# A change to a kernel

A Trainium2 kernel in Tile. Each change is traced through the code before it is run; then its result is given, and at the end why.

## The reference

~~~python
import math
import jax, jax.numpy as jnp
from jax import lax
import numpy as np
D_MODEL = 1024
BATCH = 1
SEQ = 1024
DEPTH = 2
CHUNK = 64
N_A = DEPTH // 2
N_B = DEPTH - N_A
GMLP_BLOCK = 128
GATE_DIM = 2 * D_MODEL
A_GROUPS = 8
A_GROUP_DIM = GATE_DIM // A_GROUPS
B_HEADS = 8
QK_NOPE = 128
QK_ROPE = 64
V_HEAD = 128
Q_LORA = 384
KV_LORA = 256
ROPE_THETA = 10000.0
Q_BLOCK = 128
D_FF = 4 * D_MODEL
EPS = 1e-6
kernel_name = "yoco_gmlp_mla_sqrelu_trunk"
def rmsnorm(x, g):
    xf = x.astype(jnp.float32)
    y = xf * lax.rsqrt(jnp.mean(xf * xf, axis=-1, keepdims=True) + EPS)
    return (y * g.astype(jnp.float32)).astype(x.dtype)
def layernorm(x, g, b):
    xf = x.astype(jnp.float32)
    mu = jnp.mean(xf, axis=-1, keepdims=True)
    var = jnp.mean(jnp.square(xf - mu), axis=-1, keepdims=True)
    y = (xf - mu) * lax.rsqrt(var + EPS)
    return (y * g.astype(jnp.float32) + b.astype(jnp.float32)).astype(x.dtype)
def rope_angles(positions):
    inv_freq = ROPE_THETA ** (-jnp.arange(0, QK_ROPE, 2, dtype=jnp.float32) / QK_ROPE)
    return positions.astype(jnp.float32)[..., None] * inv_freq
def apply_rope(x, ang):
    xf = x.astype(jnp.float32)
    x1, x2 = jnp.split(xf, 2, axis=-1)
    c, s = jnp.cos(ang), jnp.sin(ang)
    return jnp.concatenate([x1 * c - x2 * s, x2 * c + x1 * s], axis=-1).astype(x.dtype)
def chunk_mask(q_idx, k_idx):
    return (k_idx[None, :] // CHUNK) <= (q_idx[:, None] // CHUNK)
def gmlp_mixer(hn, w_in, ln_g, ln_b, w_s, b_s, w_out):
    B, S, _ = hn.shape
    z = jax.nn.gelu(hn @ w_in, approximate=False)
    u, v = jnp.split(z, 2, axis=-1)
    v = layernorm(v, ln_g, ln_b)
    nb = S // GMLP_BLOCK
    vb = v.reshape(B, nb, GMLP_BLOCK, A_GROUPS, A_GROUP_DIM)
    idx = jnp.arange(GMLP_BLOCK)
    ws = jnp.where(chunk_mask(idx, idx)[None], w_s, jnp.zeros_like(w_s))
    sv = jnp.einsum('gij,bnjgc->bnigc', ws, vb) + b_s.T[None, None, :, :, None]
    return (u * sv.reshape(B, S, GATE_DIM)) @ w_out
def shared_latent_kv(h, positions, src_g, w_kv_a, kv_a_g, w_kv_b):
    B, S, _ = h.shape
    hn = rmsnorm(h, src_g)
    ckv = hn @ w_kv_a
    c_kv, k_pe = ckv[..., :KV_LORA], ckv[..., KV_LORA:]
    c_kv = rmsnorm(c_kv, kv_a_g)
    kv = (c_kv @ w_kv_b).reshape(B, S, B_HEADS, QK_NOPE + V_HEAD)
    k_nope, v = kv[..., :QK_NOPE], kv[..., QK_NOPE:]
    k_pe = apply_rope(k_pe, rope_angles(positions))
    return k_nope, k_pe, v
def chunk_causal_mla_attention(q_nope, q_pe, k_nope, k_pe, v):
    B, S, H, _ = q_nope.shape
    nb = S // Q_BLOCK
    qn = q_nope.reshape(B, nb, Q_BLOCK, H, QK_NOPE).transpose(1, 0, 2, 3, 4)
    qp = q_pe.reshape(B, nb, Q_BLOCK, H, QK_ROPE).transpose(1, 0, 2, 3, 4)
    k_idx = jnp.arange(S)
    scale = (QK_NOPE + QK_ROPE) ** -0.5
    def one_block(args):
        qn_b, qp_b, i = args
        s = (jnp.einsum('bqhd,bkhd->bhqk', qn_b, k_nope).astype(jnp.float32)
             + jnp.einsum('bqhd,bkd->bhqk', qp_b, k_pe).astype(jnp.float32)) * scale
        q_idx = i * Q_BLOCK + jnp.arange(Q_BLOCK)
        s = jnp.where(chunk_mask(q_idx, k_idx)[None, None], s, jnp.finfo(jnp.float32).min)
        p = jax.nn.softmax(s, axis=-1).astype(v.dtype)
        return jnp.einsum('bhqk,bkhd->bqhd', p, v)
    out = lax.map(one_block, (qn, qp, jnp.arange(nb)))
    return out.transpose(1, 0, 2, 3, 4).reshape(B, S, H, V_HEAD)
def mla_mixer(hn, kv, positions, w_q_a, q_g, w_q_b, w_o):
    B, S, _ = hn.shape
    k_nope, k_pe, v = kv
    cq = rmsnorm(hn @ w_q_a, q_g)
    q = (cq @ w_q_b).reshape(B, S, B_HEADS, QK_NOPE + QK_ROPE)
    q_nope = q[..., :QK_NOPE]
    q_pe = apply_rope(q[..., QK_NOPE:], rope_angles(positions)[:, :, None, :])
    o = chunk_causal_mla_attention(q_nope, q_pe, k_nope, k_pe, v)
    return o.reshape(B, S, B_HEADS * V_HEAD) @ w_o
def sq_relu_mlp(hn, w1, w2):
    return jnp.square(jax.nn.relu(hn @ w1)) @ w2
def setup_inputs(seed: int = 0) -> dict:
    key = jax.random.key(seed)
    ks = jax.random.split(key, 24)
    def nrm(k, shape, fan_in, mult=1.0):
        return jax.random.normal(k, shape, jnp.float32) * (mult * fan_in ** -0.5)
    def gain(k, shape):
        return 1.0 + 0.05 * jax.random.normal(k, shape, jnp.float32)
    x = jax.random.normal(ks[0], (BATCH, SEQ, D_MODEL), jnp.float32)
    offset = jax.random.randint(ks[1], (BATCH, 1), 0, 4096, dtype=jnp.int32)
    positions = offset + jnp.arange(SEQ, dtype=jnp.int32)[None, :]
    return {
        "x": x,
        "positions": positions,
        "norm_mix_g": gain(ks[2], (DEPTH, D_MODEL)),
        "norm_mlp_g": gain(ks[3], (DEPTH, D_MODEL)),
        "a_w_in": nrm(ks[4], (N_A, D_MODEL, 2 * GATE_DIM), D_MODEL),
        "a_ln_v_g": gain(ks[5], (N_A, GATE_DIM)),
        "a_ln_v_b": 0.02 * jax.random.normal(ks[6], (N_A, GATE_DIM), jnp.float32),
        "a_w_s": nrm(ks[7], (N_A, A_GROUPS, GMLP_BLOCK, GMLP_BLOCK), GMLP_BLOCK, 0.5),
        "a_b_s": 1.0 + 0.1 * jax.random.normal(ks[8], (N_A, A_GROUPS, GMLP_BLOCK), jnp.float32),
        "a_w_out": nrm(ks[9], (N_A, GATE_DIM, D_MODEL), GATE_DIM),
        "b_w_q_a": nrm(ks[10], (N_B, D_MODEL, Q_LORA), D_MODEL),
        "b_q_norm_g": gain(ks[11], (N_B, Q_LORA)),
        "b_w_q_b": nrm(ks[12], (N_B, Q_LORA, B_HEADS * (QK_NOPE + QK_ROPE)), Q_LORA),
        "b_w_o": nrm(ks[13], (N_B, B_HEADS * V_HEAD, D_MODEL), B_HEADS * V_HEAD),
        "kv_src_norm_g": gain(ks[14], (D_MODEL,)),
        "kv_w_a": nrm(ks[15], (D_MODEL, KV_LORA + QK_ROPE), D_MODEL),
        "kv_a_norm_g": gain(ks[16], (KV_LORA,)),
        "kv_w_b": nrm(ks[17], (KV_LORA, B_HEADS * (QK_NOPE + V_HEAD)), KV_LORA),
        "mlp_w1": nrm(ks[18], (DEPTH, D_MODEL, D_FF), D_MODEL),
        "mlp_w2": nrm(ks[19], (DEPTH, D_FF, D_MODEL), D_FF, 0.5),
        "final_norm_g": gain(ks[20], (D_MODEL,)),
    }
def reference(x, positions, norm_mix_g, norm_mlp_g, a_w_in, a_ln_v_g, a_ln_v_b, a_w_s,
              a_b_s, a_w_out, b_w_q_a, b_q_norm_g, b_w_q_b, b_w_o, kv_src_norm_g, kv_w_a,
              kv_a_norm_g, kv_w_b, mlp_w1, mlp_w2, final_norm_g):
    h = x
    kv = None
    for l in range(DEPTH):
        hn = rmsnorm(h, norm_mix_g[l])
        if l < N_A:
            h = h + gmlp_mixer(hn, a_w_in[l], a_ln_v_g[l], a_ln_v_b[l], a_w_s[l],
                               a_b_s[l], a_w_out[l])
        else:
            j = l - N_A
            h = h + mla_mixer(hn, kv, positions, b_w_q_a[j], b_q_norm_g[j], b_w_q_b[j], b_w_o[j])
        h = h + sq_relu_mlp(rmsnorm(h, norm_mlp_g[l]), mlp_w1[l], mlp_w2[l])
        if l == N_A - 1:
            kv = shared_latent_kv(h, positions, kv_src_norm_g, kv_w_a, kv_a_norm_g, kv_w_b)
    return rmsnorm(h, final_norm_g)
_drawn_inputs = setup_inputs
def setup_inputs(seed=0):
    import zlib
    import numpy as np
    out = dict(_drawn_inputs(seed))
    spreads = {}
    factors = {'a_ln_v_g': 4.544,
     'a_ln_v_b': 8.0,
     'b_q_norm_g': 8.0,
     'kv_src_norm_g': 5.178,
     'kv_a_norm_g': 5.189}
    for name, (base, spread) in spreads.items():
        noise = np.random.default_rng([zlib.crc32(name.encode()), seed]).standard_normal(out[name].shape)
        drawn = base * np.exp(spread * noise) if base else spread * noise
        out[name] = __import__('jax').numpy.asarray(drawn.astype(out[name].dtype))
    for name, factor in factors.items():
        out[name] = (out[name] * factor).astype(out[name].dtype)
    return out
~~~

## The kernel

This version passes the check below. Parts that the changes do not touch are left out, as marked.

~~~python
import math
from contextlib import ExitStack
import concourse.bass as bass
import concourse.tile as tile
from concourse import mybir
from concourse.masks import make_identity
from concourse._compat import with_exitstack
F32 = mybir.dt.float32
F32R = mybir.dt.float32r
I32 = mybir.dt.int32
BF16 = mybir.dt.bfloat16
AF = mybir.ActivationFunctionType
# ... lines 13 to 16 left out
P = 128
S = 1024
D = 1024
NT = S // P
NK = D // P
GATE = 2 * D
GROUPS = 8
BLK = 128
H = 8
DN = 128
DR = 64
DV = 128
QL = 384
KVL = 256
# ... lines 31 to 38 left out
N_ST = 4
# ... lines 40 to 46 left out
    for _ in range(n):
# ... lines 48 to 54 left out
def trunk_kernel(ctx: ExitStack, tc: tile.TileContext, ins, out):
    nc = tc.nc
    cpool = ctx.enter_context(tc.tile_pool(name="cpool", bufs=1))
# ... lines 58 to 60 left out
    stp = ctx.enter_context(tc.tile_pool(name="stp", bufs=N_ST))
    t2p = ctx.enter_context(tc.tile_pool(name="t2p", bufs=N_T2))
    dpool = ctx.enter_context(tc.tile_pool(name="dpool", bufs=1, space=DRAM))
    psp = ctx.enter_context(tc.tile_pool(name="psp", bufs=8, space=PSUM))
    uid = [0]
    def nm(s):
        uid[0] += 1
        return f"{s}{uid[0]}"
    def slot(shape, dt, name):
        return act.tile(shape, dt, tag="s", name=nm(name))
    def wslot(shape, dt, name):
        return wp.tile(shape, dt, tag="w", name=nm(name))
    def t2(shape, name, dt=F32):
        return t2p.tile(shape, dt, tag="t2", name=nm(name))
    def ps(name):
        return psp.tile([P, 512], F32, tag="ps", name=nm(name))
    def flat(ap):
        return ap.rearrange("p a b -> p (a b)")
# ... lines 79 to 87 left out
    rows = [
# ... lines 89 to 117 left out
    def gain(name, k):
        c = gcol[name] + k
        return gT[:, c:c + 1]
    def rsqrt(dst, src, mult, n):
        xx = cpool.tile([P, 8], F32, tag="rs_x", bufs=2, name=nm("rsx"))[:, :n]
        ii = cpool.tile([P, 8], I32, tag="rs_i", bufs=2, name=nm("rsi"))[:, :n]
        aa = cpool.tile([P, 8], F32, tag="rs_a", bufs=2, name=nm("rsa"))[:, :n]
        yy = cpool.tile([P, 8], F32, tag="rs_y", bufs=2, name=nm("rsy"))[:, :n]
        nc.vector.tensor_scalar(xx, src, mult, EPS, op0=ALU.mult, op1=ALU.add)
        nc.vector.tensor_scalar(ii, xx.bitcast(I32), 1, None, op0=ALU.logical_shift_right)
        nc.vector.tensor_scalar(yy.bitcast(I32), ii, -1.0, float(0x5F3759DF), op0=ALU.mult, op1=ALU.add)
        for it in range(3):
            nc.vector.scalar_tensor_tensor(aa, yy, -0.5, xx, op0=ALU.mult, op1=ALU.mult)
            nc.vector.tensor_tensor(aa, aa, yy, op=ALU.mult)
            nc.vector.scalar_tensor_tensor(dst if it == 2 else yy, aa, 1.5, yy, op0=ALU.add, op1=ALU.mult)
    def tok_sums(ssq, j, name):
        p = ps(name)
        for t in range(4):
            nc.tensor.matmul(p[:, t:t + 1], lhsT=ssq[:, (4 * j + t) * P:(4 * j + t + 1) * P], rhs=ones[:, 0:1],
                             start=True, stop=True)
        return p[:, 0:4]
    def bcast_rows(dst, col, j):
        pp = ps("bcp")
        for t in range(4):
            dg = cpool.tile([P, P], F32, tag="dg", bufs=2, name=nm("dg"))
# ... lines 143 to 151 stand in the diff
    PASSES = ((0, 0), (0, 1), (1, 0))
    def quarter(raw):
        q = []
        for p in range(4):
            x = slot([P, 2, 512], F32R, "xq")
            split(x[:, 0], x[:, 1], raw[p // 2][:, p % 2])
            q.append(x)
        return q
    def tsum(dst, a, b, op, engines=None):
        for x, y, z, e in zip(dst, a, b, engines or (nc.vector, nc.vector)):
            e.tensor_tensor(flat(x), flat(y), flat(z), op=op)
# ... lines 163 to 172 left out
    def load_rows(src, k_par, csl, pool=None):
        shape = [P, 4, csl.stop - csl.start]
        r = slot(shape, F32, "wr") if pool == "s" else wrp.tile(shape, F32, tag="wr", name=nm("wr"))
        nc.sync.dma_start(r, src[k_par][:, :, csl])
        return r
    def by_parity(w):
        return w.rearrange("(p i q) c -> i q p c", i=2, q=P)
    TENG = (nc.vector, nc.gpsimd)
    class Resident:
        def __init__(self, raw, flip):
            self.raw, self.flip = raw, flip
            self.B, self.X = None, {}
        def __getitem__(self, n):
            f, raw = self.flip, self.raw
            if n not in self.X:
# ... lines 188 to 192 left out
                B = self.B
# ... lines 194 to 205 left out
    def pair_block(X, R, finish):
        lo, hi = slice(0, P), slice(P, 2 * P)
# ... lines 208 to 210 left out
        S1 = stp.tile([P, 4, P], F32, tag="st", name=nm("S1"))
        nc.gpsimd.tensor_tensor(S1, A21, A22, op=ALU.add)
        S2 = stp.tile([P, 4, P], F32, tag="st", name=nm("S2"))
# ... lines 214 to 240 left out
    h_d = [scratch(1, f"h_d{i}")[0] for i in range(4)]
    y_d = [scratch(4, f"y_d{i}") for i in range(2)]
    g_d = scratch(2, "g_d")
    o_d = scratch(1, "o_d")
    NF = DR // 2
    cosT = cpool.tile([P, NT, NF], F32, name="cosT")
    sinT = cpool.tile([P, NT, NF], F32, name="sinT")
    def rope_tables():
        import numpy as np
        pos = t2([NT, 2, P], "pos")
        pos_i = pos[:, 0].bitcast(I32)
        nc.sync.dma_start(pos_i, ins["positions"].rearrange("o (t p) -> (o t) p", p=P))
        nc.vector.tensor_copy(pos[:, 1], pos_i)
        pps = ps("pps")
        nc.tensor.transpose(pps[:, :NT], pos[:, 1], ident[:NT, :NT])
        posT = cpool.tile([P, NT], F32, name="posT")
# ... lines 257 to 270 stand in the diff
        pieces = _inv_2pi_pieces(5)
        first = True
        for a, ps_ in ((hi, pieces[:5]), (lo, pieces[:4])):
            for c in ps_:
                nc.vector.tensor_scalar(it[:, 0], a, c, None, op0=ALU.mult)
                nc.vector.scalar_tensor_tensor(acc if first else f, a, c, it[:, 0], op0=ALU.mult, op1=ALU.subtract)
# ... lines 277 to 301 stand in the diff
    raw0 = {}
    def x_half(j, xt):
        for i in range(2):
            raw0[i, j] = [slot([P, 2, 512], F32, "xr") for _ in range(2)]
            for pp in range(2):
                for p2 in range(2):
                    k = 2 * (2 * pp + p2) + i
                    pt = ps("xtp")
# ... lines 310 to 348 left out
    v_d = dpool.tile([GROUPS, 2, P, 4, 256], F32, name="v_d")
    stats = cpool.tile([P, NT, GROUPS, 6], F32, name="stats")
    for g2 in range(GROUPS // 2):
        R = R_v if g2 == 0 else {(m, a): v_rows(g2, m, a) for a, m in ((0, 0), (1, 0), (0, 1), (1, 1))}
        def tok_prod(o, src, xq, first):
            w = [wslot([P, 4, 256], F32R, "wv") for _ in range(2)]
            split(w[0], w[1], src)
            for t in range(4):
                oo = o[t // 2][:, (t % 2) * 256:(t % 2 + 1) * 256]
                for p in range(4):
                    for ip, (wi, xi) in enumerate(((0, 0), (1, 0), (0, 1))):
                        nc.tensor.matmul(oo, lhsT=xq[p][:, xi, t * P:(t + 1) * P], rhs=w[wi][:, p, :],
                                         start=first and t % 2 == 0 and p == 0 and ip == 0,
                                         stop=p == 3 and ip == 2, skip_group_check=True)
        def bank(ap):
            return ap.rearrange("p (a b) -> p a b", b=256)
        def v_out(V, m, j, psum=None):
            for t in range(4):
# ... lines 367 to 373 stand in the diff
        for q in range(2):
            nc.scalar.copy(V11[:, 2 * q:2 * q + 2], bank(a[q]))
        b = [ps("vb") for _ in range(2)]
        tok_prod(b, R[0, 1], X0[2], True)
        for q in range(2):
            nc.vector.tensor_tensor(V11[:, 2 * q:2 * q + 2], bank(b[q]), V11[:, 2 * q:2 * q + 2], op=ALU.add)
        v_out(V11, 0, 0)
        S1 = wslot([P, 4, 256], F32, "vS1")
        nc.gpsimd.tensor_tensor(S1, R[1, 0], R[1, 1], op=ALU.add)
# ... lines 383 to 387 left out
        nc.gpsimd.tensor_tensor(S1, S1, R[0, 0], op=ALU.subtract)
# ... lines 389 to 392 left out
        nc.gpsimd.tensor_tensor(R[0, 0], R[0, 0], R[1, 0], op=ALU.subtract)
# ... lines 394 to 399 left out
        nc.gpsimd.tensor_tensor(S1, R[0, 1], S1, op=ALU.subtract)
# ... lines 401 to 413 left out
    def spatial(g):
# ... lines 415 to 420 left out
        wsT = cpool.tile([P, 2, P], F32R, tag="wsT", bufs=2, name=nm("wsT"))
# ... lines 422 to 424 left out
        B2 = cpool.tile([P, 2, P], F32, tag="B2", bufs=2, name=nm("B2"))
# ... lines 426 to 430 left out
    for g in range(GROUPS):
        R = [in_rows(a, slice(g * 256, (g + 1) * 256)) for a in range(2)]
        wsT, B2 = spat.pop(0)
        if g + 1 < GROUPS:
            spat.append(spatial(g + 1))
        V = []
        for j in range(2):
            v = slot([P, 4, 256], F32, "V")
            nc.sync.dma_start(v, v_d[g, j])
            for t in range(4):
                nc.vector.tensor_scalar(v[:, t, :], v[:, t, :], mv[:, 4 * j + t, 0:1], rstd[:, 4 * j + t:4 * j + t + 1],
                                        op0=ALU.subtract, op1=ALU.mult)
            V.append(v)
        def gate(m, j, u, in_psum):
            sl = slice(j * 512, (j + 1) * 512)
            if in_psum:
                src, u = u, t2([P, 512], "u")
                nc.vector.tensor_tensor(u, src, rbc[:, sl], op=ALU.mult)
            else:
# ... lines 450 to 472 stand in the diff
            while waiting:
                after(*waiting.pop(0))
        for ch in range(nch):
            wk = by_parity(wsrc[ch * 1024:(ch + 1) * 1024])
            B, R = {}, []
            def loadB(i, j):
                B[i, j] = []
                for pp in range(2):
                    r = slot([P, 2, 512], F32, "yr")
# ... lines 482 to 488 stand in the diff
                load_acc(0, 0)
            loadR(1)
            loadB(*((1, 0) if order[1] == 2 else (0, 1)))
# ... lines 492 to 503 stand in the diff
                x = acc[i, j][m // 2][:, m % 2]
                flush()
                if last and ch == nch - 1:
                    hn = t2([P, 512], "hn")
                    nc.vector.tensor_tensor(hn, src, x, op=ALU.add)
                    if hnext is not None:
                        nc.scalar.dma_start(hnext[i, j, m // 2][:, m % 2], hn)
                    waiting.append((i, j, m, hn, x))
                else:
# ... lines 513 to 525 stand in the diff
                    if n == 5:
                        S1 = stp.tile([P, 4, P], F32, tag="st", name=nm("S1"))
                        nc.gpsimd.tensor_tensor(S1, A21, A22, op=ALU.add)
                        nc.gpsimd.tensor_tensor(A21, A11, A21, op=ALU.subtract)
                        nc.gpsimd.tensor_tensor(A11, S1, A11, op=ALU.subtract)
                    elif n == 3:
                        nc.gpsimd.tensor_tensor(A12, A12, A11, op=ALU.subtract)
# ... lines 533 to 541 left out
                        put(0, 1, m, o, False)
                    elif n == 6:
                        put(0, 1, m, o, False)
                    elif n == 7:
                        put(1, 1, m, o, True)
                    elif n == 4:
# ... lines 548 to 555 stand in the diff
            nc.scalar.activation(ssq[:, sl], hn, AF.Square)
        else:
            sq = t2([P, 512], "sq")
            nc.scalar.activation(sq, hn, AF.Square)
            nc.gpsimd.tensor_tensor(ssq[:, sl], ssq[:, sl], sq, op=ALU.add)
    def collector(gname):
        ssq = cpool.tile([P, S], F32, tag="ssq", name=nm("ssq"))
        order = {}
        def after(i, j, p, hn, x):
            if gname is None:
                nc.scalar.copy(x, hn)
            else:
                nc.scalar.mul(x, hn, gain(gname, 2 * p + i))
            first = order.setdefault(j, (i, p))
# ... lines 570 to 577 stand in the diff
        rb = cpool.tile([P, S], F32, tag="rbc", name=nm("rbc"))
# ... lines 579 to 584 stand in the diff
                    for q in range(2):
                        rq = r2[:, 4 * q:4 * q + 4]
                        nc.vector.tensor_scalar(rq, tok_sums(ssq, q, "tsum"), 1.0 / D, EPS, op0=ALU.mult, op1=ALU.add)
                        nc.vector.reciprocal(rq, rq)
                        bcast_rows(rb, r2, q)
# ... lines 590 to 603 stand in the diff
            self.wt = []
            for k in range(NK):
                r = t2([P, cols], tag + "wr")
                nc.sync.dma_start(r, wsrc[k * P:(k + 1) * P, :])
                w = {"wr": lambda: wrp.tile([P, 2, cols], F32R, tag="wr", name=nm("wl")),
                     "w": lambda: wslot([P, 2, cols], F32R, "wl"),
                     "s": lambda: slot([P, 2, cols], F32R, "wl")}[place[k]]()
                split_gain(w[:, 0], w[:, 1], r, gain(gname, k))
                self.wt.append(w)
            self.ss = cpool.tile([P, NT], F32, name=tag + "ss")
# ... lines 614 to 620 stand in the diff
                if tt % 2 == 0:
                    self.raw[t // 2] = slot([P, 2, cols], F32, self.tag + "raw")
                o = ps("lps")[:, :cols]
                for k in range(NK):
                    for ip, (wi, xi) in enumerate(((0, 0), (1, 0), (0, 1))):
# ... lines 626 to 642 stand in the diff
                    nc.tensor.transpose(pt[:, t * P:(t + 1) * P], self.raw[tb // 2][:, tb % 2, k * P:(k + 1) * P], ident)
                self.T[k][j] = x = slot([P, 2, 512], F32R, self.tag + "T")
                split_gain(x[:, 0], x[:, 1], pt, gain(self.gn, k))
    kpe = []
    def rope_key(raw, j):
        kr = t2([P, 4, 1, DR], "kr")
        for q in range(2):
            rope(kr[:, 2 * q:2 * q + 2], raw[2 * j + q][:, :, KVL:KVL + DR].unsqueeze(2), 4 * j + 2 * q, 2, 1)
        kh = t2([P, 4, 2, DR], "kh", F32R)
        kl = t2([P, 4, 2, DR], "kl", F32R)
        for d in range(2):
            nc.vector.tensor_copy(kh[:, :, d, :], kr[:, :, 0, :])
            nc.vector.tensor_tensor(kl[:, :, d, :], kr[:, :, 0, :], kh[:, :, d, :].bitcast(F32), op=ALU.subtract)
        return kh, kl
    def rope_key_T(kx):
        kp = slot([P, 2, 512], F32R, "kpe")
        for part in range(2):
            pt = ps("kpt")
            for i in range(4):
# ... lines 662 to 691 stand in the diff
                r = t2([P, 4, DR], "wqr")
                nc.sync.dma_start(r, wqb[:, k, 4 * hh:4 * hh + 4, DN:DN + DR])
                split(self.w[k][:, 0], self.w[k][:, 1], flat(r))
            self.out = [slot([P, S], F32R, "qpe") for _ in range(4)]
        def rotate(self, j):
            self.qq = []
            for q in range(2):
                o = ps("qpps")
                for t2_ in range(2):
                    t = 2 * q + t2_
                    for k in range(3):
# ... lines 703 to 713 stand in the diff
                pt = ps("qpt")
                for t in range(4):
                    nc.tensor.transpose(pt[:, t * P:(t + 1) * P].bitcast(F32R), flat(self.qq[t // 2][:, t % 2, h]), identr)
                nc.vector.tensor_copy(self.out[h][:, j * 512:(j + 1) * 512], pt)
# ... lines 718 to 726 stand in the diff
            o = ps(name + "p")
            for k in range(len(T)):
                for ip, (wi, xi) in enumerate(PASSES):
                    nc.tensor.matmul(o, lhsT=w[wi][:, k, :], rhs=T[k][j][:, xi, :],
                                     start=k == 0 and ip == 0, stop=k == len(T) - 1 and ip == 2)
            x = slot([P, 2, 512], F32R, name)
            split(x[:, 0], x[:, 1], o)
            res.append(x)
        return res
    def values_w(hp):
        return [small_w(wkvb[:, k, 2 * hp:2 * hp + 2, DN:DN + DV], [P, 2, DV], "wv") for k in range(2)]
    def values(wv):
        vt = []
        for tp in range(NT // 2):
            o = ps("vvps")
            for i in range(2):
                t = 2 * tp + i
                for k in range(2):
                    for ip, (wi, xi) in enumerate(((0, 0), (1, 0), (0, 1))):
                        nc.tensor.matmul(o[:, i * 256:(i + 1) * 256],
                                         lhsT=ckvT[k][t // 4][:, xi, (t % 4) * P:(t % 4 + 1) * P], rhs=flat(wv[k][wi]),
                                         start=k == 0 and ip == 0, stop=k == 1 and ip == 2)
            v = slot([P, 2, 2, 2 * DV], F32R, "vt")
            split(v[:, 0], v[:, 1], o.rearrange("p (a b) -> p a b", b=256))
            vt.append(v)
        return vt
# ... lines 753 to 759 stand in the diff
        for i in (2 * jp + half,):
            nk = (i + 1) * P
            chunks = [(c, min(512, nk - c * 512)) for c in range((nk + 511) // 512)]
            sc = [ps("sc") for _ in chunks]
            ti = slice((i % 4) * P, (i % 4 + 1) * P)
            qp = qh[:, i * P:(i + 1) * P]
            ql = qt[i // 4]
# ... lines 767 to 779 left out
            pr = wrp.tile([P, S], F32, tag="wr", name=nm("prob"))
# ... lines 781 to 789 left out
    def turn(jp, prob):
        PT = []
        for g in range(jp + 1):
            pt = ps("ptp")
            blocks = [(0, 0), (0, 1), (1, 0), (1, 1)] if g < jp else [(0, 0), (0, 1), (1, 1)]
            for n, (b, ii) in enumerate(blocks):
                kb = 2 * g + b
                nc.tensor.transpose(pt[:, n * P:(n + 1) * P], prob[ii][:, kb * P:(kb + 1) * P], ident)
            n = len(blocks) * P
            x = wslot([P, 2, 512], F32R, "PT")
            split(x[:, 0, :n], x[:, 1, :n], pt[:, :n])
            PT.append(x)
        return PT
    def mix(h, jp, PT):
# ... lines 804 to 807 left out
        for kb in range(nkb):
            q0 = P if kb == nkb - 1 else 0
            c0 = 256 * (kb % 2)
            for ip, (vi, pi) in enumerate(PASSES):
                nc.tensor.matmul(po[:, q0:256], lhsT=vt[kb // 2][:, vi, kb % 2, vsl],
                                 rhs=PT[kb // 2][:, pi, c0:c0 + 256 - q0],
                                 start=(kb == 0 and ip == 0), stop=(kb == nkb - 1 and ip == 2))
        if (h, jp // 2) not in ofs:
            ofs[h, jp // 2] = [t2([P, 512], "of"), 0]
        of = ofs[h, jp // 2]
        nc.scalar.copy(of[0][:, (jp % 2) * 256:(jp % 2 + 1) * 256], po[:, :256])
        of[1] += 1
# ... lines 820 to 850 stand in the diff
                    w["k"] = keys_w(h + 1)
                w["q"] = queries_w(h + 1)
            elif at == 1:
                if h > 0:
                    kts[h + 1] = project(w["k"], ckvT, "kt")
                if h % 2 == 1:
                    w["v"] = values_w(h // 2 + 1)
            elif at == 2:
                qts[h + 1] = project(w["q"], cqT, "qt")
# ... lines 860 to 866 stand in the diff
            rq.turn(0)
        elif h == 2 and at == 3:
# ... lines 869 to 876 stand in the diff
    count = [0, 0]
    def after4(i, j, p, hn, x):
        nc.scalar.mul(x, hn, gain("final", 2 * p + i))
        pt = ps("fin")
        for t in range(4):
            nc.tensor.transpose(pt[:, t * P:(t + 1) * P], x[:, t * P:(t + 1) * P], ident)
# ... lines 883 to 887 left out
        if count[j] == NK:
            rj = rf4[:, 4 * j:4 * j + 4]
            rsqrt(rj, tok_sums(ssq4, j, "sums4"), 1.0 / D, 4)
            od = out[0].rearrange("(j t q) d -> j q t d", j=2, q=P)
            for p_ in range(4):
                for t in range(4):
                    o = ot[p_, j][:, t, :]
                    if t % 2 == 0:
                        nc.vector.tensor_scalar(o, o, rj[:, t:t + 1], None, op0=ALU.mult)
# ... lines 897 to 903 stand in the diff
def kernel(**inputs):
    import numpy as np
    import concourse.bacc as bacc
    from concourse.bass_utils import run_bass_kernel_spmd
    nc = bacc.Bacc("TRN2", target_bir_lowering=False, num_devices=1)
# ... lines 909 to 918 left out
~~~

## The check

Each version is built for the chip and then run in the instruction-level simulator with its race detector on. The run must end, and the outputs must be finite and agree with the reference within bounds. A version can fail by a data race, a semaphore race, a deadlock, NaN or inf, wrong values, a read of memory that it has not written, or a refusal by the build. The simulator fills memory that was never written with NaN and refuses most reads of bytes that still belong to an earlier tile. Tile gives a tile its slot at its first write; tiles of one tag take their slots in the order in which the code first writes them, while other ready work may be reordered; a deadlock over slots is found when the kernel is built. The race detector takes semaphore waits and drains, with what follows from them, as order. Queue order serves between TensorE's matmuls and transposes, except in the row-tile case below; on another engine it does not order a compute instruction's write after an earlier compute instruction's read, whatever the distance. It also counts as data races, when nothing orders them, two engines on one PSUM bank and 32-partition quadrant, reads included; two matmuls from different row tiles of one tiling mode into one bank and quadrant; and two Pool instructions in which different Q7 cores both read or both write the same 16 partitions, the cores being counted from each operand's start partition. A wait on an engine's compute instruction covers its earlier compute instructions. Most reads of SBUF or PSUM bytes last written under another tensor's name are refused, padding included.

## Change 1, to the kernel above

~~~diff
--- before.py
+++ after.py
@@ -143,9 +143,9 @@
             nc.vector.tensor_scalar(dg, ident, col[:, 4 * j + t:4 * j + t + 1], None, op0=ALU.mult)
             nc.tensor.matmul(pp[:, t * P:(t + 1) * P], lhsT=ones, rhs=dg, start=True, stop=True)
         nc.vector.tensor_copy(dst[:, j * 512:(j + 1) * 512], pp)
-    def split(hi, lo, src):
+    def split(hi, lo, src, eng=nc.vector):
         nc.scalar.copy(hi, src)
-        nc.vector.tensor_tensor(lo, src, hi.bitcast(F32), op=ALU.subtract)
+        eng.tensor_tensor(lo, src, hi.bitcast(F32), op=ALU.subtract)
     def split_gain(hi, lo, src, g):
         nc.scalar.mul(hi, src, g)
         nc.vector.scalar_tensor_tensor(lo, src, g, hi.bitcast(F32), op0=ALU.mult, op1=ALU.subtract)
@@ -257,14 +257,16 @@
         nc.vector.tensor_copy(posT, pps[:, :NT])
         invf = (THETA ** (-np.arange(0, DR, 2) / float(DR))).astype(np.float32)
         fr = slot([P, 4, NT * NF], F32, "rope_f")
-        it = t2([P, 2, NT * NF], "rope_i", I32)
-        rr = t2([P, NT * NF], "rope_r", F32R)
+        i2 = slot([P, 4, NT * NF], F32R, "rope_i")
+        it, rr = i2[:, 0:2].bitcast(I32), i2[:, 2]
         ang, lo, acc, f = (fr[:, i] for i in range(4))
         invt = cpool.tile([P, NF], F32, name="invt")
         for j in range(NF):
             nc.gpsimd.memset(invt[:, j:j + 1], float(invf[j]))
+        yield
         for t in range(NT):
-            nc.vector.tensor_scalar(ang[:, t * NF:(t + 1) * NF], invt, posT[:, t:t + 1], None, op0=ALU.mult)
+            nc.gpsimd.tensor_scalar(ang[:, t * NF:(t + 1) * NF], invt, posT[:, t:t + 1], None, op0=ALU.mult)
+        yield
         nc.vector.tensor_copy(rr, ang)
         hi = rr.bitcast(F32)
         nc.vector.tensor_tensor(lo, ang, hi, op=ALU.subtract)
@@ -277,25 +279,28 @@
                 if not first:
                     nc.vector.tensor_tensor(acc, acc, f, op=ALU.add)
                 first = False
+                yield
         nc.vector.tensor_copy(it[:, 0], acc)
         nc.vector.tensor_tensor(acc, acc, it[:, 0], op=ALU.subtract)
+        yield
         def wrap(u):
             nc.vector.scalar_tensor_tensor(u, u, 0.5, u, op0=ALU.is_gt, op1=ALU.subtract)
             nc.vector.scalar_tensor_tensor(u, u, 0.5, u, op0=ALU.is_gt, op1=ALU.subtract)
         wrap(acc)
         nc.vector.tensor_scalar(f, acc, 0.25, None, op0=ALU.add)
         wrap(f)
+        yield
         nc.scalar.activation(flat(sinT), acc, AF.Sin, scale=2.0 * math.pi)
         nc.scalar.activation(flat(cosT), f, AF.Sin, scale=2.0 * math.pi)
-    def rope(dst, src, t0, nt, nh):
+    def rope(dst, src, t0, nt, nh, eng=nc.vector):
         c = cosT[:, t0:t0 + nt, :].unsqueeze(2).broadcast_to([P, nt, nh, NF])
         s = sinT[:, t0:t0 + nt, :].unsqueeze(2).broadcast_to([P, nt, nh, NF])
         x1, x2 = src[:, :, :, 0:NF], src[:, :, :, NF:DR]
         for (p1, p2, op, d) in ((x1, x2, ALU.subtract, dst[:, :, :, 0:NF]), (x2, x1, ALU.add, dst[:, :, :, NF:DR])):
             tt = t2([P, 2, nt, nh, NF], "rt")
-            nc.vector.tensor_tensor(tt[:, 0], p1, c, op=ALU.mult)
-            nc.vector.tensor_tensor(tt[:, 1], p2, s, op=ALU.mult)
-            nc.vector.tensor_tensor(d, tt[:, 0], tt[:, 1], op=op)
+            eng.tensor_tensor(tt[:, 0], p1, c, op=ALU.mult)
+            eng.tensor_tensor(tt[:, 1], p2, s, op=ALU.mult)
+            eng.tensor_tensor(d, tt[:, 0], tt[:, 1], op=op)
     ssx = cpool.tile([P, NT], F32, name="ssx")
     rx = cpool.tile([P, NT], F32, name="rx")
     rbc = cpool.tile([P, S], F32, tag="rbc", name="rbc_u")
@@ -367,7 +372,7 @@
                 src = V[:, t, :] if psum is None else psum[t // 2][:, (t % 2) * 256:(t % 2 + 1) * 256]
                 nc.scalar.activation(V[:, t, :], src, AF.Gelu, scale=rx[:, 4 * j + t:4 * j + t + 1])
                 nc.vector.bn_stats(stats[:, 4 * j + t, 2 * g2 + m, :], V[:, t, :])
-            nc.scalar.dma_start(v_d[2 * g2 + m, j], V)
+            nc.sync.dma_start(v_d[2 * g2 + m, j], V)
         a = [ps("va") for _ in range(2)]
         tok_prod(a, R[0, 0], X0[1], True)
         V11 = slot([P, 4, 256], F32, "V")
@@ -450,23 +455,27 @@
                 nc.vector.tensor_tensor(u, u, rbc[:, sl], op=ALU.mult)
             nc.scalar.activation(u, u, AF.Gelu)
             vh = wslot([P, 2, 4, P], F32R, "vh")
-            split(vh[:, 0], vh[:, 1], V[j][:, :, m * P:(m + 1) * P])
-            pv = ps("svp")
-            for t in range(4):
-                for ip, (vi, wi) in enumerate(PASSES):
-                    nc.tensor.matmul(pv[:, t * P:(t + 1) * P], lhsT=vh[:, vi, t, :], rhs=wsT[:, wi, :],
-                                     start=ip == 0, stop=ip == 2)
+            split(vh[:, 0], vh[:, 1], V[j][:, :, m * P:(m + 1) * P], nc.gpsimd)
             sv = t2([P, 4, P], "sv")
-            nc.vector.scalar_tensor_tensor(
-                sv, pv.rearrange("p (a b) -> p a b", b=P), gain("lng", 2 * g + m),
-                B2[:, m, :].unsqueeze(1).broadcast_to([P, 4, P]), op0=ALU.mult, op1=ALU.add)
+            for q in range(2):
+                pv = ps("svp")
+                for t in range(2):
+                    for vi in range(2):
+                        nc.tensor.matmul(pv[:, t * 256:(t + 1) * 256], lhsT=vh[:, vi, 2 * q + t, :], rhs=flat(wsT),
+                                         start=vi == 0, stop=vi == 1)
+                pv = pv.rearrange("p (t w b) -> p t w b", t=2, w=2)
+                sq = sv[:, 2 * q:2 * q + 2]
+                nc.vector.scalar_tensor_tensor(sq, pv[:, :, 1], gain("lng", 2 * g + m),
+                                               B2[:, m, :].unsqueeze(1).broadcast_to([P, 2, P]),
+                                               op0=ALU.mult, op1=ALU.add)
+                nc.vector.scalar_tensor_tensor(sq, pv[:, :, 0], gain("lng", 2 * g + m), sq, op0=ALU.mult, op1=ALU.add)
             nc.vector.tensor_tensor(u, u, flat(sv), op=ALU.mult)
-            nc.scalar.dma_start(g_d[g // 4, m, j, g % 4 // 2][:, g % 2], u)
+            nc.sync.dma_start(g_d[g // 4, m, j, g % 4 // 2][:, g % 2], u)
         pair_block(X0, R, gate)
-    def down(y, nch, wsrc, hprev, hnext, after, order=(1, 2, 5, 6, 7, 4, 3)):
-        acc = {(i, j): [slot([P, 2, 512], F32, "acc") for _ in range(2)] for i in range(2) for j in range(2)}
+    def down(acc, y, nch, wsrc, hprev, hnext, after, order=(1, 2, 5, 6, 7, 4, 3), last=None, rpool=(None, "s")):
         waiting = []
         def load_acc(i, j):
+            acc[i, j] = [slot([P, 2, 512], F32, "acc") for _ in range(2)]
             for pp in range(2):
                 nc.sync.dma_start(acc[i, j][pp], hprev[i, j, pp])
         def flush():
@@ -482,7 +491,7 @@
                     nc.sync.dma_start(r, y[ch, i, j, pp])
                     B[i, j].append(r)
             def loadR(m):
-                R.append([load_rows(wk, a, slice(m * 256, (m + 1) * 256), "s" if m >= 2 else None) for a in range(2)])
+                R.append([load_rows(wk, a, slice(m * 256, (m + 1) * 256), rpool[m // 2]) for a in range(2)])
             loadB(0, 0)
             loadR(0)
             if ch == 0:
@@ -492,12 +501,15 @@
             loadR(2)
             loadR(3)
             if ch == 0:
-                load_acc(1, 1)
-                load_acc(0, 1)
-            loadB(*((0, 1) if order[1] == 2 else (1, 0)))
-            loadB(1, 1)
-            if ch == 0:
-                load_acc(1, 0)
+                yield
+            def load_rest():
+                if ch == 0:
+                    load_acc(1, 1)
+                    load_acc(0, 1)
+                loadB(*((0, 1) if order[1] == 2 else (1, 0)))
+                loadB(1, 1)
+                if ch == 0:
+                    load_acc(1, 0)
             lo, hi = slice(0, P), slice(P, 2 * P)
             a = [ps("da") for _ in range(4)]
             def put(i, j, m, src, last):
@@ -513,13 +525,13 @@
                     nc.vector.tensor_tensor(x, src, x, op=ALU.add)
             for n in order:
                 if n == 5:
-                    tsum(B[0, 0], B[0, 1], B[0, 0], ALU.subtract)
+                    tsum(B[0, 0], B[0, 1], B[0, 0], ALU.subtract, TENG)
                 elif n == 6:
-                    tsum(B[0, 0], B[1, 1], B[0, 0], ALU.subtract)
+                    tsum(B[0, 0], B[1, 1], B[0, 0], ALU.subtract, TENG)
                 elif n == 7:
-                    tsum(B[0, 1], B[1, 1], B[0, 1], ALU.subtract)
+                    tsum(B[0, 1], B[1, 1], B[0, 1], ALU.subtract, TENG)
                 elif n == 4:
-                    tsum(B[1, 0], B[1, 0], B[0, 0], ALU.subtract)
+                    tsum(B[1, 0], B[1, 0], B[0, 0], ALU.subtract, TENG)
                 xq = quarter(B[{2: (1, 0), 7: (0, 1), 4: (1, 0), 3: (1, 1)}.get(n, (0, 0))])
                 for m in range(4):
                     A11, A21, A12, A22 = R[m][0][:, :, lo], R[m][0][:, :, hi], R[m][1][:, :, lo], R[m][1][:, :, hi]
@@ -548,8 +560,15 @@
                         put(1, 0, m, o, True)
                     else:
                         put(0, 1, m, o, True)
+                    if n == 1 and m == 3:
+                        load_rest()
+                    if last is not None and ch == nch - 1 and n == order[-1] and m == 1:
+                        last()
+                yield
         flush()
-        return acc
+    def run(g):
+        for _ in g:
+            pass
     def squares(ssq, i, j, p, hn):
         sl = slice(j * 512, (j + 1) * 512)
         if (i, p) == (0, 0):
@@ -570,8 +589,9 @@
             squares(ssq, *((0, j, 0) if first == (i, p) else (1, j, 1)), hn)
         return ssq, after
     ssq1, after1 = collector("mlp0")
-    raw1 = down(g_d, 2, ins["a_w_out"][0], h_d[0], h_d[1], after1)
-    def mlp(l, raw, ssq, hprev, hnext, after):
+    raw1 = {}
+    run(down(raw1, g_d, 2, ins["a_w_out"][0], h_d[0], h_d[1], after1))
+    def mlp(l, raw, ssq, hprev, hnext, after, acc, between=iter(()), last=None):
         w1 = by_parity(ins["mlp_w1"][l])
         X = Resident(raw, 1)
         r2 = cpool.tile([P, NT], F32, tag="r2", bufs=1, name=nm("r2"))
@@ -579,6 +599,8 @@
         for f in range(DFF // 256):
             R = [load_rows(w1, a ^ 1, slice(f * 256, (f + 1) * 256)) for a in range(2)]
             def relu2(m, b, z, in_psum):
+                if f > 1:
+                    next(between, None)
                 j = b ^ 1
                 rj = rb[:, j * 512:(j + 1) * 512]
                 if f == 0 and (m, b) == (0, 1):
@@ -590,14 +612,11 @@
                 y = t2([P, 512], "y")
                 nc.vector.tensor_tensor(y, z, rj, op=ALU.mult)
                 nc.vector.scalar_tensor_tensor(y, z, 0.0, y, op0=ALU.max, op1=ALU.mult)
-                nc.scalar.dma_start(y_d[l][f // 4, m, j, f % 4 // 2][:, f % 2], y)
+                nc.sync.dma_start(y_d[l][f // 4, m, j, f % 4 // 2][:, f % 2], y)
             pair_block(X, R, relu2)
-        return down(y_d[l], 4, ins["mlp_w2"][l], hprev, hnext, after)
-    rope_tables()
-    ssq2, after2 = collector(None)
-    raw2 = mlp(0, raw1, ssq1, h_d[1], h_d[2], after2)
+        run(down(acc, y_d[l], 4, ins["mlp_w2"][l], hprev, hnext, after, last=last))
     rh = cpool.tile([P, NT], F32, name="rh")
-    X2 = {}
+    X2, raw2 = {}, {}
     class Latent:
         def __init__(self, wsrc, gname, cols, nlat, gn, tag, place):
             self.cols, self.nlat, self.gn, self.tag = cols, nlat, gn, tag
@@ -614,7 +633,7 @@
             self.rl = cpool.tile([P, NT], F32, name=tag + "rl")
             self.raw = {}
             self.T = [[None, None] for _ in range(nlat // P)]
-        def rows(self, j):
+        def rows(self, j, then=None):
             cols, nlat = self.cols, self.nlat
             for tt in range(4):
                 t = 4 * j + tt
@@ -626,17 +645,20 @@
                         nc.tensor.matmul(o, lhsT=X2[k % 2, j][k // 2][:, xi, tt * P:(tt + 1) * P],
                                          rhs=self.wt[k][:, wi, :],
                                          start=k == 0 and ip == 0, stop=k == NK - 1 and ip == 2)
+                if tt == 0 and then is not None:
+                    then()
                 rr = self.raw[t // 2][:, t % 2, :]
                 nc.scalar.mul(rr, o, rh[:, t:t + 1])
                 junk = t2([P, QL], "junk")
                 nc.scalar.activation(junk[:, :nlat], rr[:, :nlat], AF.Square, accum_out=self.ss[:, t:t + 1])
-        def finish(self, j):
+        def normalise(self, j):
             nlat = self.nlat
             rsqrt(self.rl[:, 4 * j:4 * j + 4], self.ss[:, 4 * j:4 * j + 4], 1.0 / nlat, 4)
             for t in range(4 * j, 4 * j + 4):
                 rr = self.raw[t // 2][:, t % 2, :nlat]
                 nc.vector.tensor_scalar(rr, rr, self.rl[:, t:t + 1], None, op0=ALU.mult)
-            for k in range(nlat // P):
+        def turn(self, j):
+            for k in range(self.nlat // P):
                 pt = ps("ltp")
                 for t in range(4):
                     tb = 4 * j + t
@@ -662,30 +684,11 @@
                 nc.tensor.transpose(pt[:, i * P:(i + 1) * P].bitcast(F32R), flat(kx[part][:, i]), identr)
             nc.vector.tensor_copy(kp[:, part], pt)
         kpe.append(kp)
-    kv = Latent(ins["kv_w_a"], "src", KVL + DR, KVL, "kvn", "kv", ["wr"] * 4 + ["w"] * 4)
-    for i in range(2):
-        X2[i, 0] = quarter(raw2[i, 0])
-    rsqrt(rh[:, 0:4], tok_sums(ssq2, 0, "sums2"), 1.0 / D, 4)
-    kv.rows(0)
-    lq = Latent(ins["b_w_q_a"][0], "mix1", QL, QL, "qn", "q", ["w"] * 2 + ["s"] * 6)
-    for i in range(2):
-        X2[i, 1] = quarter(raw2[i, 1])
-    lq.rows(0)
-    rsqrt(rh[:, 4:8], tok_sums(ssq2, 1, "sums2"), 1.0 / D, 4)
-    kv.rows(1)
-    kx = rope_key(kv.raw, 0)
-    kv.finish(0)
-    rope_key_T(kx)
-    lq.rows(1)
-    kx = rope_key(kv.raw, 1)
-    kv.finish(1)
-    rope_key_T(kx)
-    lq.finish(0)
-    ckvT, cqT = kv.T, lq.T
     wqb = ins["b_w_q_b"][0].rearrange("(k p) (h c) -> p k h c", p=P, c=DN + DR)
     wkvb = ins["kv_w_b"].rearrange("(k p) (h c) -> p k h c", p=P, c=DN + DV)
     class RopeQueries:
-        def __init__(self, hh):
+        def __init__(self, hh, eng):
+            self.eng = eng
             wa, wb = wslot([P, 2, 2, 4 * DR], F32R, "wqp"), wslot([P, 2, 2, 4 * DR], F32R, "wqp")
             self.w = [wa[:, 0], wa[:, 1], wb[:, 0]]
             for k in range(3):
@@ -703,11 +706,13 @@
                         for ip, (wi, xi) in enumerate(((0, 0), (1, 0), (0, 1))):
                             nc.tensor.matmul(o[:, t2_ * 256:(t2_ + 1) * 256], lhsT=cqT[k][j][:, xi, t * P:(t + 1) * P],
                                              rhs=self.w[k][:, wi, :], start=k == 0 and ip == 0, stop=k == 2 and ip == 2)
+                qs = t2([P, 2, 4, DR], "qs")
+                nc.scalar.copy(qs, o.rearrange("p (a b c) -> p a b c", a=2, b=4))
                 rot = t2([P, 2, 4, DR], "rot")
-                rope(rot, o.rearrange("p (a b c) -> p a b c", a=2, b=4), 4 * j + 2 * q, 2, 4)
+                rope(rot, qs, 4 * j + 2 * q, 2, 4, self.eng[q])
                 qx = slot([P, 2, 4, 2, DR], F32R, "qx")
                 for t2_ in range(2):
-                    split(qx[:, t2_, :, 0, :], qx[:, t2_, :, 1, :], rot[:, t2_])
+                    split(qx[:, t2_, :, 0, :], qx[:, t2_, :, 1, :], rot[:, t2_], nc.gpsimd)
                 self.qq.append(qx)
         def turn(self, j):
             for h in range(4):
@@ -718,9 +723,9 @@
     def small_w(src, shape, name):
         r = t2(shape, name + "r")
         nc.sync.dma_start(r, src)
-        w = [stp.tile(shape, F32R, tag="st", name=nm(name)) for _ in range(2)]
-        split(w[0], w[1], r)
-        return w
+        w = stp.tile([shape[0], 2] + shape[1:], F32R, tag="st", name=nm(name))
+        split(w[:, 0], w[:, 1], r)
+        return [w[:, 0], w[:, 1]]
     def project(w, T, name):
         res = []
         for j in range(2):
@@ -753,7 +758,15 @@
     def keys_w(h):
         return small_w(wkvb[:, :, h, 0:DN], [P, 2, DN], "wk")
     def queries_w(h):
-        return small_w(wqb[:, :, h, 0:DN], [P, 3, DN], "wq")
+        r = t2([P, 3, DN], "wqr")
+        nc.sync.dma_start(r, wqb[:, :, h, 0:DN])
+        if h == 0:
+            w = wslot([P, 2, 3, DN], F32R, "wq")
+            w = [w[:, 0], w[:, 1]]
+        else:
+            w = [stp.tile([P, 3, DN], F32R, tag="st", name=nm("wq")) for _ in range(2)]
+        split(w[0], w[1], r)
+        return w
     scale = float(DN + DR) ** -0.5
     def scores(h, jp, prob, half):
         kt, qt, qh = kts[h], qts[h], qpe[h]
@@ -820,31 +833,70 @@
         if of[1] == 2:
             nc.scalar.dma_start(o_d[0, h % 2, jp // 2, h // 4][:, h // 2 % 2], of[0])
     kts, qts, vts, qpe = {}, {}, {}, []
-    vts[0] = values(values_w(0))
-    kts[0] = project(keys_w(0), ckvT, "kt")
-    lq.finish(1)
-    rq = RopeQueries(0)
+    ssq2, after2 = collector(None)
+    L = {}
+    def first_half():
+        for i in range(2):
+            X2[i, 0] = quarter(raw2[i, 0])
+        L["kv"] = Latent(ins["kv_w_a"], "src", KVL + DR, KVL, "kvn", "kv", ["s"] * 8)
+    mlp(0, raw1, ssq1, h_d[1], h_d[2], after2, raw2, rope_tables(), first_half)
+    def factors(j):
+        rsqrt(rh[:, 4 * j:4 * j + 4], tok_sums(ssq2, j, "sums2"), 1.0 / D, 4)
+    kv = L["kv"]
+    lq = Latent(ins["b_w_q_a"][0], "mix1", QL, QL, "qn", "q", ["w"] * 4 + ["wr"] * 4)
+    kv.rows(0, lambda: factors(0))
+    for i in range(2):
+        X2[i, 1] = quarter(raw2[i, 1])
+    lq.rows(0)
+    kx = rope_key(kv.raw, 0)
+    kv.normalise(0)
+    kv.rows(1, lambda: factors(1))
+    rope_key_T(kx)
+    kv.turn(0)
+    lq.normalise(0)
+    kx = rope_key(kv.raw, 1)
+    kv.normalise(1)
+    ckvT, cqT = kv.T, lq.T
+    wv, wk, wk1 = values_w(0), keys_w(0), keys_w(1)
+    lq.rows(1)
+    rope_key_T(kx)
+    kv.turn(1)
+    lq.turn(0)
+    lq.normalise(1)
+    vts[0] = values(wv)
+    kts[0] = project(wk, ckvT, "kt")
+    rq = RopeQueries(0, (nc.vector, nc.gpsimd))
+    wq = queries_w(0)
+    lq.turn(1)
     qpe += rq.out
     rq.rotate(0)
-    kts[1] = project(keys_w(1), ckvT, "kt")
+    qts[0] = project(wq, cqT, "qt")
     rq.turn(0)
-    rq.rotate(1)
-    qts[0] = project(queries_w(0), cqT, "qt")
-    rq.turn(1)
     steps = [(h, jp) for h in range(H) for jp in range(NT // 2)]
     prob = {st: [] for st in steps}
     scores(*steps[0], prob[steps[0]], 0)
     scores(*steps[0], prob[steps[0]], 1)
+    kts[1] = project(wk1, ckvT, "kt")
+    rq.rotate(1)
+    raw3 = {}
     w = {}
+    ssq3, after3 = collector("mlp1")
+    w_o = down(raw3, o_d, 1, ins["b_w_o"][0], h_d[2], h_d[3], after3, (1, 5, 2, 6, 7, 4, 3), rpool=("s", "s"))
     for n, (h, jp) in enumerate(steps):
         at = n % 4
         nxt = steps[n + 1] if n + 1 < len(steps) else None
+        if n == 28:
+            next(w_o)
         if nxt:
             scores(*nxt, prob[nxt], 0)
+        else:
+            next(w_o)
         PT = turn(jp, prob.pop((h, jp)))
         if nxt:
             scores(*nxt, prob[nxt], 1)
         mix(h, jp, PT)
+        if n == 0:
+            rq.turn(1)
         if h + 1 < H:
             if at == 0:
                 if h > 0:
@@ -860,7 +912,7 @@
                 if h % 2 == 1:
                     vts[h // 2 + 1] = values(w["v"])
         if h == 1 and at == 3:
-            rq = RopeQueries(1)
+            rq = RopeQueries(1, (nc.gpsimd, nc.gpsimd))
             qpe += rq.out
             rq.rotate(0)
         elif h == 2 and at == 1:
@@ -869,8 +921,7 @@
             rq.rotate(1)
         elif h == 3 and at == 0:
             rq.turn(1)
-    ssq3, after3 = collector("mlp1")
-    raw3 = down(o_d, 1, ins["b_w_o"][0], h_d[2], h_d[3], after3, (1, 5, 2, 6, 7, 4, 3))
+    run(w_o)
     ot = {}
     ssq4 = cpool.tile([P, S], F32, tag="ssq", name="ssq4")
     rf4 = cpool.tile([P, NT], F32, name="rf4")
@@ -897,7 +948,7 @@
                     else:
                         nc.scalar.mul(o, o, rj[:, t:t + 1])
                 nc.sync.dma_start(od[j][:, :, p_ * 256:(p_ + 1) * 256], ot[p_, j])
-    mlp(1, raw3, ssq3, h_d[3], None, after4)
+    mlp(1, raw3, ssq3, h_d[3], None, after4, {})
 _INS = ["x", "positions", "norm_mix_g", "norm_mlp_g", "a_w_in", "a_ln_v_g", "a_ln_v_b", "a_w_s",
         "a_b_s", "a_w_out", "b_w_q_a", "b_q_norm_g", "b_w_q_b", "b_w_o", "kv_src_norm_g", "kv_w_a",
         "kv_a_norm_g", "kv_w_b", "mlp_w1", "mlp_w2", "final_norm_g"]
~~~

### Trace

1. The hunks in order.
 - `split` and `rope` gain an engine argument. `bcast_rows` is only context.
 - `rope_tables` becomes a generator. `it` and `rr` move from t2 tiles into one "s" tile `i2` [P,4,256]. The `ang` products move to GpSimd.
 - `v_out`, `gate` and `relu2` stores move to the sync queue.
 - `gate`: spatial matmuls use 256 moving columns, two "svp" banks and a GpSimd split.
 - `down` becomes a generator with `acc` passed in. Part of its loads move into `load_rest`, and there are new `last` and `rpool` arguments. Some `tsum` calls use `TENG`.
 - `mlp` takes `acc`, `between` and `last`. `Latent.finish` splits into `normalise` and `turn`, and `rows` takes `then`.
 - `RopeQueries` copies PSUM to `qs` before the rotation. `small_w` uses one stp tile, and `queries_w` has two forms.
 - The attention prologue is reordered. The output projection `w_o` is advanced inside the step loop.

2. GpSimd operands. Does any moved operation reach PSUM, which the Trainium skill's PSUM page forbids to GpSimd? `gate` splits from `V[j]`, a slot loaded by DMA, into `vh`, a wslot. `rope(rot, qs, ...)` reads `qs`, which `nc.scalar.copy(qs, o.rearrange(...))` fills from PSUM on ScalarE, and cosT and sinT from cpool. The `ang` products read `invt` and `posT`, both cpool tiles. All are SBUF and start at partition 0, so each Q7 core keeps its own partitions. Closed.

3. The spatial product. For q=0, t=0, vi=0 and 1 write `pv[:, 0:256]`; then t=1 starts columns 256:512. Does the second start destroy the first group? It clears bits over the bank but not data, and the t=0 group has already finished with vi=1. `p (t w b)` with t=2, w=2, b=128 makes 512. Both vi sums are in each half, and the two `scalar_tensor_tensor` calls add w=1 and w=0 with the gain, with `B2` once. The product gains the low-by-low term, which is only more exact. Each call has one PSUM input. Closed.

4. `rope_tables`. Are the tables complete before `rope` reads them? Yields: one after the memsets, one after the `ang` loop, nine in the pieces loop (5+4), one after the subtraction, one after the second `wrap`: 13. Fourteen `next` calls finish it. `relu2` calls `next` for f = 2 to 15; with the four (m, b) blocks of a pair that is 56 calls. `sinT` and `cosT` are written well before `rope_key`. `it` and `rr` are parts of one tile, and `it[:, 0]`, `rr` are written before they are read. Closed.

5. `first_half` in the last pass of `down`. It runs at ch=3, n=3, m=1 and quarters `raw2[0,0]` and `raw2[1,0]`. Block (1,0) ends with n==4's `put(1, 0, m, o, True)`; its last waiting entry is flushed by the n=3, m=0 put, so `after2` has written x. Block (0,0)'s final put is in left-out lines, but order's last product only puts (0,1). The kv weights take eight "s" slots; the slot count is left out, so a full sum cannot be formed. The remaining matmuls of m=2, 3 do not need those weights.

6. `factors` and `ssq`. `then()` runs after the first tile's matmuls and before `rh` is read by `nc.scalar.mul(rr, o, rh[:, t:t + 1])`. For j=1, `factors(1)` runs in `kv.rows(1, ...)`, and `lq.rows(1)` comes later. `lq.rows(0)` follows `factors(0)`. `ssq3` is named early but first written in `after3`, after both `factors`. Closed.

7. `load_rest` for the default order. n=1 uses B[0,0]; n=2 uses B[1,0], loaded before the loop. Others arrive after n=1, m=3. Whether n=1 puts into another `acc` depends on lines 533 to 541, left out; not decided here.

8. `w_o`: nch=1, y=`o_d`, order (1,5,...). Who writes each block before it is loaded? `mix` stores `o_d[0, h % 2, jp // 2, h // 4][:, h // 2 % 2]` when `of[1] == 2`, that is after jp=1 or jp=3. The first `next(w_o)` at n=28 (h=7, jp=0) loads (0,0) and, since order[1] is 5, (0,1). Those are even heads; the last, h=6, jp=3, is stored in step n=27. These reads are good.

9. The second `next(w_o)`. `nxt` is None only at n=31 (h=7, jp=3), and there the `else: next(w_o)` stands before `PT = turn(...)` and before `mix(h, jp, PT)`. It resumes after `if ch == 0: yield`, defines `load_rest`, and runs product n=1 for m=0 to 3. The new test `if n == 1 and m == 3: load_rest()` sits inside the m loop, and the next `yield` is after that loop. So does `load_rest` run inside this same `next`? Yes.

10. Its loads: `loadB(1, 0)` reads odd heads, j=0; h=7 stored that in step 29 (jp=1), so it is written. `loadB(1, 1)` reads `y[0, 1, 1, pp]` for pp=0 and 1. For pp=1 the halves are h=5 (index 0) and h=7 (index 1). The h=7 half comes from `ofs[7, 1]`, whose count is 1 after jp=2 at n=30. It reaches 2 only in `mix(7, 3)`, called later in step 31. Thus `nc.sync.dma_start(r, y[ch, i, j, pp])` precedes, in program order, the only store of `o_d[0,1,1,1][:, 1]`.

11. Can Tile's dependencies rescue it? Tile follows the traced accesses: the load comes first and the store becomes a later write after a read. `o_d` has no other writer in the printed lines; `mix` alone stores to it. The old code called `down(o_d, ...)` after the step loop, so it had no such gap. The load takes bytes never written, on every schedule, and the values then feed `tsum` and the products n=6, 7 and 3.

12. Remaining places: `small_w` writes one stp tile of [P,2,...] and returns its two halves; `queries_w(0)` uses a wslot, with both halves written by `split`. `rq.rotate(1)` and `rq.turn(1)` follow `lq.turn(1)`; head 0's steps with i below 4 use only columns of j=0. `scores` for jp=2 first appear at n=1, after `rq.turn(1)` at n=0. Closed.

13. Ranking: the certain fault is the early load of `o_d[0,1,1,1][:, 1]` in step 31, before `mix(7, 3)` stores it. Slot pressure in "s" and "t2" is only possible. The forecast is a read of DRAM that was never written; its NaN filling makes a NaN report the nearest alternative.

Verdict before the run: it reads memory that it has not written, or goes out of bounds (chance of passing: 4 in 100).

### Result

The version produced NaN or inf.

~~~text
NonfiniteError: o_d_109 has 65536 nan elements, 50%
~~~

## Trying a fix

Steps 9 to 11 found it. `o_d_109` fits the [128, 2, 512] block `o_d[0,1,1,1]`: 65536 = 128 * 512, its unwritten index 1, 50%. `load_rest` must follow `mix(7, 3)`; placing it behind the product's `yield` keeps product 1 early.

~~~diff
--- before.py
+++ after.py
@@ -561,9 +561,9 @@
                     else:
                         put(0, 1, m, o, True)
-                    if n == 1 and m == 3:
-                        load_rest()
                     if last is not None and ch == nch - 1 and n == order[-1] and m == 1:
                         last()
                 yield
+                if n == 1:
+                    load_rest()
         flush()
     def run(g):
~~~

In step 31 the generator now stops after product 1; `run(w_o)` resumes it after `mix(7, 3)`, so the last store precedes the load. Product 5 needs only the blocks loaded at n=28. Where `run` drives `down`, program order is unchanged. The "s" tiles of `load_rest` are requested later, after the last reads of attention's tiles, which should ease slots. A later fault in `w_o` or the second `mlp`, hidden by the NaN, remains possible. Chance of passing: 86 in 100.

The patched version passed the check.

The run confirms the patch: no NaN remains, and no second fault shows in `w_o` or the second `mlp`; the patched version was not run on a chip. It cures the fault. It gives up issuing the three accumulator loads of `load_rest`, `loadB(1, 0)` and the `pp` = 0 load of `loadB(1, 1)`, whose sources were already stored, ahead of `mix(7, 3)`. Product 1 stays early. No other place needs mending for the check; no hunk was tested alone. The try's "Product 5 needs only the blocks loaded at n=28" holds for the operands that it multiplies; where its result is put stands partly in left-out lines, and `load_rest` still runs before product 5.

## Why change 1 failed

The deciding rules are the check's, that memory that was never written holds NaN, and Tile's, that among the accesses it follows a load sees only the stores that program order puts before it. Tile would hold the later store behind the load, so no wait could supply the bytes. Before the change, `down(o_d, ...)` was called after the step loop, which put every store by `mix` ahead of every load.

A chip would be harmed: by the code's order it would load stale DRAM bytes for head 7. Not run.

The trace in hindsight. The trace reached the cause in steps 9 to 11. The check, however, reported non-finite data, while step 13 said "The forecast is a read of DRAM that was never written" and named a NaN report only as the nearest alternative.

Step 11 undercounts: "the values then feed `tsum` and the products n=6, 7 and 3". Product n=4 is fed as well, since n=6 overwrites `B[0, 0]` from `B[1, 1]` and n=4 subtracts `B[0, 0]`; that makes four products.

Step 7 was left open and step 5 partly rests on left-out lines. The patched version keeps those parts of the change, apart from where `load_rest` is called, and passes, so neither place fails the check, nor does the slot pressure of step 13 with the loads placed as patched.

To carry over. When a generator is advanced early to overlap other work, list every load up to its next `yield` and check that, where the kernel itself writes the source, the store stands earlier in program order: before that particular `next`, or in the generator ahead of the load.
